# A change to a kernel

A Trainium2 kernel in Tile. Each change is traced through the code before it is run; then its result is given, and at the end why.

## The inputs

From the reference program:

~~~python
D_MODEL = 1024
BATCH = 1
SEQ = 1024
DEPTH = 1
GRID_W = 64
CTX_LEN = 256
N_FOURIER_GROUPS = 4
FOURIER_GROUP_W = 128
FOURIER_W = N_FOURIER_GROUPS * FOURIER_GROUP_W
N_HEADS = 8
QK_NOPE = 64
QK_ROPE = 32
HEAD_QK = QK_NOPE + QK_ROPE
V_DIM = 64
Q_LORA = 256
KV_LORA = 128
MLA_W = N_HEADS * V_DIM
N_BRANCH = 2
D_FF = 4 * D_MODEL
D_IN = FOURIER_W + Q_LORA + KV_LORA + QK_ROPE + N_BRANCH * D_MODEL
ROPE_THETA = 10000.0
Q_BLOCK = 128
EPS = 1e-6
DEPTH_2 = 2
N_MEM = 256
D_MAIN = D_MODEL
N_POOL_GROUPS = 4
POOL_WINDOWS = (2, 4, 8, 16)
POOL_GROUP = D_MAIN // N_POOL_GROUPS
FOX_HEADS = 16
FOX_HEAD_DIM = D_MAIN // FOX_HEADS
MEM_HEADS = 4
MEM_HEAD_DIM = 128
D_MEM = MEM_HEADS * MEM_HEAD_DIM
D_MIX = D_MAIN + D_MEM
D_IN_2 = 2 * D_MIX
N_A = DEPTH_2 // 2
N_B = DEPTH_2 - N_A
ALPHA = (2 * DEPTH_2) ** 0.25
BETA = (8 * DEPTH_2) ** -0.25
LN_EPS = 1e-5
_drawn_inputs = setup_inputs
def setup_inputs(seed=0):
    out = dict(first_inputs(seed))
    for name, value in second_inputs(seed + 1).items():
        if name != "x":
            out[name + "_2"] = value
    return out
def setup_inputs(seed=0):
    import zlib
    import numpy as np
    out = dict(_drawn_inputs(seed))
    spreads = {}
    factors = {'ctx': 8.0,
     'c_ctx': 6.529,
     'norm1_g': 7.826,
     'b_gate': 8.0,
     'q_norm_g': 8.0,
     'w_qb': 3.868,
     'kv_norm_g': 8.0,
     'q_gain': 8.0,
     'k_gain': 8.0,
     'mem_2': 3.037,
     'w_mem_kv_2': 2.868,
     'pool_scale_2': 3.3}
    for name, (base, spread) in spreads.items():
        noise = np.random.default_rng([zlib.crc32(name.encode()), seed]).standard_normal(out[name].shape)
        drawn = base * np.exp(spread * noise) if base else spread * noise
        out[name] = __import__('jax').numpy.asarray(drawn.astype(out[name].dtype))
    for name, factor in factors.items():
        out[name] = (out[name] * factor).astype(out[name].dtype)
    return out
~~~

## The kernel

This version passes the check below. Parts that the changes do not touch are left out, as marked.

~~~python
import math
from collections import deque
from contextlib import ExitStack
import numpy as np
import concourse.bass as bass
import concourse.tile as tile
from concourse import mybir
from concourse._compat import with_exitstack
F32 = mybir.dt.float32
F32R = mybir.dt.float32r
AF = mybir.ActivationFunctionType
ALU = mybir.AluOpType
AX = mybir.AxisListType
PSUM = bass.MemoryType.PSUM
DRAM = bass.MemoryType.DRAM
S = 1024
D = 1024
KD = 8
NCTX = 256
NMEM = 256
FW = 512
QL = 256
KVL = 128
RP = 32
HQ = 96
NH = 8
NK = S + NCTX
DFF = 4096
FH = 16
FD = 64
MH = 4
DMIX = 1536
KMIX = 12
WINDOWS = (2, 4, 8, 16)
ALPHA = 4.0 ** 0.25
EPS = 1e-6
LN_EPS = 1e-5
NEG = -(2.0 ** 100)
AHEAD = 2
C_RATE = 10.0
RAWB = 9
D_GATES = 2
MLA_RATE = 2.0
FOX_RATE = 3.5
PB = 5
LAST_RATE = 4.0
MEM_RATE = 12.0
QKB = 4
FOX_DELAY = 0.45
class Filler:
    def __init__(self):
        self.queue = deque()
        self.rate = 0.0
        self.owed = 0.0
    def add(self, *gens):
        self.queue.extend(gens)
    def deal(self, weight):
        self.owed += self.rate * weight
        while self.owed >= 1.0 and self.queue:
            self.owed -= 1.0
            self.one()
    def one(self):
        try:
            next(self.queue[0])
        except StopIteration:
            self.queue.popleft()
    def drain(self, until=lambda: False):
        while self.queue and not until():
            self.one()
        self.owed = 0.0
# ... lines 71 to 79 left out
):
# ... lines 81 to 85 left out
    def pool(name, bufs=1, space=None, side=None):
        kw = dict(name=name, bufs=bufs)
        if space is not None:
            kw["space"] = space
        if side is not None:
            kw["side"] = side
        if space is not DRAM:
            kw["reuse_waits"] = "tile"
        return tc.tile_pool(**kw)
    const = ctx.enter_context(pool("const"))
    wst = ctx.enter_context(ExitStack())
    wp = wst.enter_context(pool("wp"))
    ps = ctx.enter_context(pool("ps", space=PSUM))
    dr = ctx.enter_context(pool("dr", space=DRAM))
    W_RAW, W_SPL = 2, 3
    PS_S, PS_F = 3, 2
    def ps_s():
        return ps.tile([128, 512], F32, tag="s", name="ps_s", bufs=PS_S)
    def ps_f():
        return ps.tile([128, 512], F32, tag="f", name="ps_f", bufs=PS_F)
    def ps_t():
        return ps.tile([128, 512], F32, tag="t", name="ps_t", bufs=2)
    def ps_o():
        return ps.tile([128, 512], F32, tag="o", name="ps_o", bufs=1)
    def dram(name, shape, dt=F32):
        return dr.tile(list(shape), dt, name=name)
    def f(ap):
        return ap.bitcast(F32)
    def act_split(hi, lo, src):
        nc.scalar.copy(out=hi, in_=src)
        nc.vector.tensor_tensor(out=lo, in0=src, in1=f(hi), op=ALU.subtract)
    def dve_split(hi, lo, src):
        nc.vector.tensor_copy(out=hi, in_=src)
        nc.vector.tensor_tensor(out=lo, in0=src, in1=f(hi), op=ALU.subtract)
    def wload(ap, wp=wp, wide=1024, spl=None):
        p, a, b = ap.shape
        raw = wp.tile([128, wide], F32, tag="wraw", name="wraw", bufs=W_RAW)
        hi = wp.tile([128, wide], F32R, tag="whi", name="whi", bufs=spl or W_SPL)
        lo = wp.tile([128, wide], F32R, tag="wlo", name="wlo", bufs=spl or W_SPL)
        n = a * b
        nc.sync.dma_start(out=raw[:, :n].rearrange("p (a b) -> p a b", a=a), in_=ap)
        nc.scalar.copy(out=hi[:, :n], in_=raw[:, :n])
        nc.vector.tensor_tensor(out=lo[:, :n], in0=raw[:, :n], in1=f(hi[:, :n]), op=ALU.subtract)
        return (hi[:, :n].rearrange("p (a b) -> p a b", a=a), lo[:, :n].rearrange("p (a b) -> p a b", a=a))
    def wcols(w2d, c0, n, k0=0, k1=None, wp=wp):
        k1 = w2d.shape[0] // 128 if k1 is None else k1
        return wload(w2d[k0 * 128:k1 * 128, c0:c0 + n].rearrange("(k p) f -> p k f", p=128), wp)
    def mm3(o, lh, ll, rh, rl, first, last):
        nc.tensor.matmul(o, lhsT=lh, rhs=rh, start=first, stop=False)
        nc.tensor.matmul(o, lhsT=lh, rhs=rl, start=False, stop=False)
        nc.tensor.matmul(o, lhsT=ll, rhs=rh, start=False, stop=last)
    def half_of(x_, k, h, n=512):
        return x_[h][:, k, 0:n] if isinstance(x_, list) else x_[:, k, h * 512:h * 512 + n]
    def proj(w, xs, nk, n, halves=(0, 1), m0=0, m1=128, psf=ps_s):
        for h in halves:
            o = psf()
            for k in range(nk):
                mm3(o[:m1 - m0, :n], w[0][:, k, m0:m1], w[1][:, k, m0:m1],
                    half_of(xs[0], k, h, n), half_of(xs[1], k, h, n), k == 0, k == nk - 1)
            yield o
    def gproj(w, xs, nk, n, evict, halves=(0, 1)):
        for h in halves:
            o = ps_f()
            for k in range(nk):
                rh, rl = half_of(xs[0], k, h, n), half_of(xs[1], k, h, n)
                for i, (a, b) in enumerate(((w[0], rh), (w[0], rl), (w[1], rh))):
                    nc.tensor.matmul(o[:, :n], lhsT=a[:, k, :], rhs=b, start=(k == 0 and i == 0), stop=(k == nk - 1 and i == 2))
                    yield
            evict(h, o)
    def gblocks(items):
        w = items[0][0]()
        for i, (_, body) in enumerate(items):
            nxt = items[i + 1][0]() if i + 1 < len(items) else None
            yield from body(w)
            w = nxt
    filler = Filler()
    ident = const.tile([128, 128], F32, name="ident")
    nc.sync.dma_start(out=ident, in_=t_ident)
    def after(inst, other):
        tc.add_manual_dep(inst.ins, other.ins.name, mybir.DependencyInfo(mybir.DependencyClass.NoSync, mybir.DependencyReason.DATA),
                          reason="order")
    def transpose(o, i):
        return nc.tensor.transpose(o, i, ident[:i.shape[0], :i.shape[0]])
    identr = const.tile([128, 128], F32R, name="identr")
    nc.scalar.copy(out=identr, in_=ident)
    ones2 = const.tile([128, 2], F32, name="ones2")
    nc.vector.memset(ones2, 1.0)
    mhalf = const.tile([128, 16], F32, name="mhalf")
    nc.vector.memset(mhalf, -0.5)
    maskr = const.tile([128, 128], F32R, name="maskr")
    cnt = const.tile([128, 4, 16], F32, name="cnt")
    def pow_mhalf(o, i, n):
        nc.gpsimd.tensor_tensor(out=o, in0=i, in1=mhalf[:, :n], op=ALU.pow)
    cols = const.tile([128, 96], F32, name="cols")
    cols2 = const.tile([128, 43], F32, name="cols2")
    C_C, C_CC, C_N1, C_N2, C_BG, C_AB = 0, 8, 16, 24, 32, 48
    C_QN, C_KN, C_LG, C_LB, C_PS = 0, 2, 3, 19, 35
    qgb = const.tile([128, HQ], F32, name="qgb")
    kgb = const.tile([128, HQ], F32, name="kgb")
    sc2 = const.tile([128, KD, 2], F32, name="sc2")
    modc = const.tile([128, 48], F32, name="modc")
    modx = const.tile([128, 32], F32, name="modx")
    a1x = const.tile([128, KD], F32, name="a1x")
    a1c = const.tile([128, KD], F32, name="a1c")
    a2x = const.tile([128, KD], F32, name="a2x")
    xtst = ExitStack()
    xp = xtst.enter_context(pool("xt"))
    rows = xp.tile([96, 128], F32, name="rows")
    rows2 = xp.tile([43, 128], F32, name="rows2")
# ... lines 195 to 197 left out
    sg = xp.tile([128, 16], F32, name="sgc")
# ... lines 199 to 221 left out
    psch = const.tile([128, KD], F32, name="psch")
# ... lines 223 to 236 left out
    def rms_cols(pool_, src, width, eps):
        junk = pool_.tile([128, D], F32, tag="junk", name="junk", bufs=1)
        ss = pool_.tile([128, 1], F32, tag="ss", name="ss", bufs=4)
        nc.scalar.activation(out=junk[:, :width], in_=src, func=AF.Square, accum_out=ss)
        r = pool_.tile([128, 1], F32, tag="rr", name="rr", bufs=4)
        nc.vector.tensor_scalar(out=r, in0=ss, scalar1=1.0 / width, scalar2=eps, op0=ALU.mult, op1=ALU.add)
        pow_mhalf(r, r, 1)
        return r
    hst = ctx.enter_context(ExitStack())
    hp = hst.enter_context(pool("hp", side="right"))
    hx = [hp.tile([128, KD, S], F32R, name=f"hx{i}") for i in range(2)]
    cst = ExitStack()
    hcp = cst.enter_context(pool("hcp", side="right"))
    hc = [hcp.tile([128, KD, NCTX], F32R, name=f"hc{i}") for i in range(2)]
# ... lines 251 to 253 left out
    def ada_block(jb, fast):
        acc = ps_s()
        da = None
        if fast:
            da = xp.tile([128, 512], F32, tag="da", name="da", bufs=2)
        for kk in range(2):
            aw = xp.tile([128, 4, 512], F32, tag="aw", name="aw", bufs=3)
# ... lines 261 to 269 left out
        ab = cols[:, C_AB + 4 * jb:C_AB + 4 * jb + 4]
        def fin(tt, src):
            nc.vector.tensor_tensor(out=mv[:, tt, c4], in0=src, in1=ab, op=ALU.add)
            if jb >= 2:
                j0 = 4 * (jb - 2)
                nc.vector.scalar_tensor_tensor(out=a1[tt][:, j0:j0 + 4], in0=mv[:, tt, c4], scalar=1.0,
                                               in1=cols[:, C_N1 + j0:C_N1 + j0 + 4], op0=ALU.add, op1=ALU.mult)
        def rest():
            mr = xp.tile([2, 512], F32, tag="mr", name="mr", bufs=2)
            nc.vector.tensor_copy(out=mr, in_=acc[:2, :])
            t = ps_t()
            for m in range(4):
                transpose(t[:, 2 * m:2 * m + 2], mr[:, m * 128:(m + 1) * 128])
            for tt in range(1 if fast else 0, 2):
                fin(tt, t[:, 0:8].rearrange("p (m t) -> p t m", t=2)[:, tt, :])
# ... lines 285 to 291 left out
    def load_x(src, t, key):
        xt = xp.tile([128, D], F32, tag="xt", name="xt", bufs=8)
        nc.sync.dma_start(out=xt, in_=src[t * 128:(t + 1) * 128, :])
        r = rms_cols(xp, xt, D, EPS)
        nc.vector.tensor_scalar(out=xt, in0=xt, scalar1=r, scalar2=None, op0=ALU.mult)
        xts[key, t] = xt
    def modulated(key, t0, nt, dst, k, tt):
        p = ps_t()
        for t in range(nt):
            transpose(p[:, t * 128:(t + 1) * 128], xts[key, t0 + t][:, k * 128:(k + 1) * 128])
        n = nt * 128
        hf = xp.tile([128, 512], F32, tag="hf", name="hf", bufs=2)
        nc.scalar.activation(out=hf[:, :n], in_=p[:, :n], func=AF.Identity,
                             scale=a1[tt][:, k:k + 1], bias=sh1[tt][:, k:k + 1])
        (act_split if k % 2 else dve_split)(dst[0][:, k, t0 * 128:t0 * 128 + n], dst[1][:, k, t0 * 128:t0 * 128 + n], hf[:, :n])
# ... lines 307 to 329 left out
    qlt = [qt_p.tile([128, 2, S], F32R, name=f"qlt{i}") for i in range(2)]
    kvt = [qt_p.tile([128, NK], F32R, name=f"kvt{i}") for i in range(2)]
    krt = qt_p.tile([128, 10, RP], F32, name="krt")
    with pool("low") as lp:
        wl = [lp.tile([128, KD, 416], F32R, name=f"wl{i}") for i in range(2)]
        for kk in range(4):
            raw = wp.tile([128, 1024], F32, tag="wraw", name="wlr", bufs=W_RAW)[:, :832].rearrange("p (a b) -> p a b", a=2)
            nc.sync.dma_start(out=raw, in_=w_in0[kk * 256:(kk + 1) * 256, FW:FW + 416].rearrange("(k p) f -> p k f", p=128))
            act_split(wl[0][:, 2 * kk:2 * kk + 2, :], wl[1][:, 2 * kk:2 * kk + 2, :], raw)
        def low(src, nt, t0, has_q):
            c0 = 0 if has_q else QL
            n = 416 - c0
            for g in range(0, nt, 4):
                m = min(4, nt - g)
                lts = []
                for t in range(g, g + m):
# ... lines 346 to 349 left out
                    lt = lp.tile([128, 384], F32, tag="lt", name="lt", bufs=6)
# ... lines 351 to 358 left out
                for j in ((0, 1, 2) if has_q else (2,)):
# ... lines 360 to 362 left out
                    hf = lp.tile([128, 512], F32, tag="hf2", name="hf2", bufs=2)
# ... lines 364 to 375 left out
    hb = const.tile([128, 16], F32, name="hb")
    nc.vector.tensor_scalar(out=hb, in0=cols[:, C_BG:C_BG + 16], scalar1=0.5, scalar2=None, op0=ALU.mult)
    def gate_item(m):
        def evict(h, o):
            sg = gst.tile([128, 512], F32, tag="sg", name="sg", bufs=2)
            nc.scalar.activation(out=sg, in_=o, func=AF.Tanh, scale=0.5, bias=hb[:, m:m + 1])
            nc.sync.dma_start(out=d_sg[m, :, h * 512:(h + 1) * 512], in_=sg)
        return (lambda: wcols(w_in0, 928 + m * 128, 128)), (lambda w: gproj(w, hx, KD, 512, evict))
    def gates(n):
        m0 = gate_next[0]
        gate_next[0] += n
        return gblocks([gate_item(m) for m in range(m0, m0 + n)])
    with pool("qk") as qp:
        rope = qp.tile([128, 8, 2, RP], F32, name="rope")
        nc.sync.dma_start(out=rope, in_=t_rope)
        tabs = []
        for nm, gb in (("q", qgb), ("k", kgb)):
            gt = qp.tile([128, 9, HQ], F32, name=f"gt{nm}")
            st = qp.tile([128, 8, RP], F32, name=f"st{nm}")
            nc.vector.tensor_copy(out=gt, in_=gb.rearrange("p (o e) -> p o e", o=1).to_broadcast([128, 9, HQ]))
            nc.vector.tensor_tensor(out=gt[:, 0:8, 64:96], in0=gt[:, 0:8, 64:96], in1=rope[:, :, 0, :], op=ALU.mult)
            gsw = qp.tile([128, RP], F32, name=f"gsw{nm}")
# ... lines 398 to 405 left out
        krg = qp.tile([128, 10, RP], F32, name="krg")
        krt2 = qp.tile([128, 8, RP], F32, tag="rtmp", name="krt2", bufs=2)
# ... lines 408 to 416 left out
        def bch(r, n):
            return r.rearrange("p (h o) -> p h o", o=1).to_broadcast([128, NH, n])
        def normed_q(raw, r, t, mine):
# ... lines 420 to 422 left out
            tmp = qp.tile([128, NH, RP], F32, tag="rtmp", name="rtmp", bufs=2)
# ... lines 424 to 434 left out
        def behind(inst, mine):
            if newest[0] is not mine:
                after(inst, newest[0])
        def head_rstd(sq, extra):
            ss = qp.tile([128, NH], F32, tag="hss", name="hss", bufs=4)
            newest[0] = nc.vector.tensor_reduce(out=ss, in_=sq, axis=AX.X, op=ALU.add)
            if extra is not None:
                nc.vector.tensor_scalar(out=ss, in0=ss, scalar1=extra, scalar2=None, op0=ALU.add)
            nc.vector.tensor_scalar(out=ss, in0=ss, scalar1=1.0 / HQ, scalar2=EPS, op0=ALU.mult, op1=ALU.add)
            pow_mhalf(ss, ss, NH)
            return ss
        def fourier_item(m):
            def evict(h, o):
                sg = gst.tile([128, 512], F32, tag="sg", name="fts", bufs=2)
                nc.scalar.copy(out=sg, in_=o)
                nc.sync.dma_start(out=d_ft[m, :, h * 512:(h + 1) * 512], in_=sg)
            return (lambda: wcols(w_in0, m * 128, 128)), (lambda w: gproj(w, hx, KD, 512, evict))
        def emit_t(raws, dst, t0, h):
            n = len(raws) * 128
            p = ps_t()
            for i, r in enumerate(raws):
                transpose(p[:HQ, i * 128:(i + 1) * 128], r[:, h, :])
            hi = qp.tile([HQ, 512], F32R, tag="thi", name="thi", bufs=2)
            lo = qp.tile([HQ, 512], F32R, tag="tlo", name="tlo", bufs=2)
            act_split(hi[:, :n], lo[:, :n], p[:HQ, :n])
            nc.sync.dma_start(out=dst[0][h, :, t0:t0 + n], in_=f(hi[:, :n]))
            nc.sync.dma_start(out=dst[1][h, :, t0:t0 + n], in_=f(lo[:, :n]))
        wk = wload(w_kvb[0].rearrange("p (a f) -> p a f", a=1), spl=W_SPL)
        krs = qp.tile([128, 10], F32, name="krs")
        for t in range(10):
            kj = qp.tile([128, RP], F32, tag="kj", name="kj", bufs=2)
            nc.scalar.activation(out=kj, in_=krt[:, t, :], func=AF.Square, accum_out=krs[:, t:t + 1])
        def key_tile(t):
            raw = qp.tile([128, NH, HQ], F32, tag="raw", name="raw", bufs=RAWB)
            sq = qp.tile([128, NH, HQ], F32, tag="sq", name="sq", bufs=2)
            vt = qp.tile([128, NH, 128], F32R, tag="vt", name="vt", bufs=2)
# ... lines 471 to 489 left out
        def query_weights():
            for i in range(2):
                wr = wp.tile([128, 1024], F32, tag="wraw", name="wqr", bufs=W_RAW)[:, :768].rearrange("p (a b) -> p a b", a=2)
                nc.sync.dma_start(out=wr, in_=w_qb[0, :, i * 384:(i + 1) * 384].rearrange("(k p) f -> p k f", p=128))
                wq.append([qp.tile([128, 2, 384], F32R, name=f"wq{i}{j}") for j in range(2)])
                act_split(wq[i][0], wq[i][1], wr)
        def query_tile(t):
            raw = qp.tile([128, NH, HQ], F32, tag="raw", name="raw", bufs=RAWB)
            sq = qp.tile([128, NH, HQ], F32, tag="sq", name="sq", bufs=2)
# ... lines 499 to 517 left out
        tiles = [(make(t0 + i), gi) for gi, (make, _, t0, n) in enumerate(groups) for i in range(n)]
# ... lines 519 to 539 left out
    def load_head(h, qh, kh, vt):
        for i in range(2):
            nc.sync.dma_start(out=f(qh[i]), in_=d_q[i][h])
            nc.sync.dma_start(out=f(kh[i]), in_=d_k[i][h])
        nc.sync.dma_start(out=f(vt), in_=d_v[:, :, h, :])
    def head_tiles(p, b):
        return ([p.tile([HQ, S], F32R, name=f"q{b}{i}") for i in range(2)],
                [p.tile([HQ, NK], F32R, name=f"k{b}{i}") for i in range(2)],
                p.tile([128, 10, 128], F32R, name=f"v{b}"))
# ... lines 549 to 552 left out
    with pool("fou") as fp:
        cs = [fp.tile([128, 256], F32R, name=f"cs{i}") for i in range(2)]
        csr = wp.tile([128, 1024], F32, tag="wraw", name="csr", bufs=W_RAW)[:, :256]
        nc.sync.dma_start(out=csr, in_=t_cs)
        act_split(cs[0], cs[1], csr)
        tb = [fp.tile([128, 4, 1024], F32R, name=f"tb{i}") for i in range(2)]
        for j in range(4):
            tr = wp.tile([128, 1024], F32, tag="wraw", name="tr", bufs=W_RAW)
# ... lines 561 to 564 left out
        for g in range(4):
            ft = fp.tile([128, S], F32, tag="ft", name="ft", bufs=1)
            nc.sync.dma_start(out=ft, in_=d_ft[g])
            sd = fp.tile([128, 512], F32, tag="sd", name="sd", bufs=1)
            vh = fp.tile([128, 1024], F32R, tag="vh", name="vh", bufs=1)
            vl = fp.tile([128, 1024], F32R, tag="vl", name="vl", bufs=1)
            v = fp.tile([128, 1024], F32, tag="v", name="v", bufs=1)
# ... lines 572 to 577 left out
            for m in range(2):
# ... lines 579 to 583 left out
                uh = fp.tile([128, 4, 256], F32R, tag="uh", name="uh", bufs=2)
                ul = fp.tile([128, 4, 256], F32R, tag="ul", name="ul", bufs=2)
                ut = fp.tile([128, 4, 256], F32, tag="v", name="ut", bufs=1)
                d13 = fp.tile([128, 256], F32, tag="d13", name="d13", bufs=1)
# ... lines 588 to 595 left out
            fm = [fp.tile([128, S], F32R, tag=f"fm{i}", name=f"fms{i}", bufs=1) for i in range(2)]
# ... lines 597 to 607 left out
    def mem_kv(mp):
        memt = [mp.tile([128, KD, NMEM], F32R, name=f"memt{i}") for i in range(2)]
        mraw = []
        for t in range(2):
            r = wp.tile([128, D], F32, tag="wraw", name="mraw", bufs=W_RAW)
# ... lines 613 to 622 left out
        def key_item(l, h):
            def evict(_, o):
                mk = [mp.tile([128, NMEM], F32R, tag=f"mk{i}", name=f"mk{i}", bufs=2) for i in range(2)]
                act_split(mk[0], mk[1], o[:, :NMEM])
                for i in range(2):
                    nc.sync.dma_start(out=d_mk[l][i][:, h, :], in_=f(mk[i]))
            return (lambda: wcols(w_mem_kv_2[l], h * 128, 128)), (lambda w: gproj(w, memt, KD, NMEM, evict, (0,)))
        def value_items(l):
            o2 = []
            def body(kk, w):
# ... lines 633 to 641 left out
                if kk == 3:
                    for t in range(2):
                        mvt = [mp.tile([128, 512], F32R, tag=f"mv{i}", name=f"mv{i}", bufs=1) for i in range(2)]
# ... lines 645 to 653 left out
    def attention(ap_, half, passes, nkeys, scale, diag, vblk, vparts, dh, finish, pbufs=3):
# ... lines 655 to 658 left out
        def scores():
            den.append(ap_.tile([128, 4, 4], F32, tag="den", name="den", bufs=3))
            for qi in range(4):
# ... lines 662 to 665 left out
                mx = ap_.tile([128, 4], F32, tag="mx", name="mx", bufs=4)
# ... lines 667 to 679 left out
                nm = ap_.tile([128, 1], F32, tag="nm", name="nm", bufs=4)
# ... lines 681 to 688 left out
                for ci, (a, b) in enumerate(chunks):
                    if diag:
                        p = ap_.tile([128, b - a], F32, tag=f"p{i}{ci}", name="p", bufs=1)
                    else:
                        p = ap_.tile([128, b - a], F32, tag=f"p{ci}", name="p", bufs=PB + ci)
# ... lines 694 to 698 left out
        def weights_t(j):
            q0 = max(0, j - 4 * half) if diag else 0
            t = ps_t()
            for qi in range(q0, 4):
                transpose(t[:, qi * 128:(qi + 1) * 128], pts[qi][j // 4][:, j % 4 * 128:j % 4 * 128 + 128])
            hi = ap_.tile([128, 512], F32R, tag="phi", name="phi", bufs=pbufs)
            lo = ap_.tile([128, 512], F32R, tag="plo", name="plo", bufs=pbufs)
            sl = slice(q0 * 128, 512)
            act_split(hi[:, sl], lo[:, sl], t[:, sl])
            return hi, lo, sl
        def reciprocals():
            rc = ap_.tile([128, 4], F32, tag="rc", name="rc", bufs=2)
# ... lines 711 to 715 left out
            rbs = ap_.tile([128, 4, 128], F32, tag="rb", name="rb", bufs=1)
# ... lines 717 to 720 left out
            rb = ap_.tile([128, 512], F32, tag="rbt", name="rbt", bufs=2)
# ... lines 722 to 760 left out
    def fold_out(ap_, o, rb, dst_dram):
        lo = ap_.tile([64, 512], F32, tag="olo", name="olo", bufs=1)
        nc.scalar.copy(out=lo, in_=o[64:128, :])
        nc.vector.tensor_tensor(out=lo, in0=o[0:64, :], in1=lo, op=ALU.add)
        nc.vector.tensor_tensor(out=lo, in0=lo, in1=rb[0:64, :], op=ALU.mult)
        nc.sync.dma_start(out=dst_dram, in_=lo)
    with pool("mla") as ap_:
        mla_t.append(head_tiles(ap_, 1))
        def ada_cols(g):
            acc = ap_.tile([128, 512], F32, tag="acc", name="acc", bufs=1)
            for k in range(KD):
                aw = ap_.tile([128, 512], F32, tag="aw", name="aw2", bufs=2)
# ... lines 773 to 786 left out
        def both(a, b):
            for _ in a:
                next(b, None)
                yield
            for _ in b:
                pass
        def late_part():
            m0 = gate_next[0]
            def ada_all():
                for g in range(8):
                    yield from ada_cols(g)
            yield from gblocks([gate_item(m) for m in range(m0, m0 + 2)])
            yield from both(gblocks([gate_item(m) for m in range(m0 + 2, 16)]), ada_all())
            hst.close()
            with pool("memp", side="right") as mp:
                yield from mem_kv(mp)
        filler.rate = MLA_RATE
        filler.add(late_part())
        def mla_units():
            for h in range(NH):
                qh, kh, vt = mla_t[h % 2]
                def fin(half, o, rb, h=h):
                    fold_out(ap_, o, rb, d_at[h // 2, (h % 2) * 64:(h % 2) * 64 + 64, half * 512:(half + 1) * 512])
                for half in range(2):
                    if half and h + 1 < NH:
                        load_head(h + 1, *mla_t[(h + 1) % 2])
                    yield 0.0, attention(ap_, half, ((qh[0], kh[0]), (qh[0], kh[1]), (qh[1], kh[0])), NK, HQ ** -0.5, False,
                                         lambda j, vt=vt: (vt[:, j, :],), 1, 64, fin)
# ... lines 815 to 822 left out
    def tok_bcast(np_, cols4):
        rb = np_.tile([128, 4, 128], F32, tag="rb4", name="rb4", bufs=1)
        nc.vector.tensor_copy(out=rb, in_=cols4.rearrange("p (t o) -> p t o", o=1).to_broadcast([128, 4, 128]))
        t = ps_t()
        for i in range(4):
            transpose(t[:, i * 128:(i + 1) * 128], rb[:, i, :])
        o = np_.tile([128, 512], F32, tag="bc", name="bc", bufs=2)
        nc.scalar.copy(out=o, in_=t)
        return o
    def tok_sum(s_):
        t = ps_t()
        for i in range(4):
            nc.tensor.matmul(t[:, 2 * i:2 * i + 2], lhsT=s_[:, i * 128:(i + 1) * 128], rhs=ones2, start=True, stop=True)
        return t[:, 0:8].rearrange("p (t o) -> p t o", o=2)[:, :, 0]
    def rstd_half(np_, src, h, eps):
        acc = np_.tile([128, 512], F32, tag="sqa", name="sqa", bufs=1)
        for k in range(KD):
            sl = src[:, k, h * 512:(h + 1) * 512]
            if k == 0:
                nc.scalar.activation(out=acc, in_=sl, func=AF.Square)
                continue
            sq = np_.tile([128, 512], F32, tag="sq", name="sq2", bufs=2)
            nc.scalar.activation(out=sq, in_=sl, func=AF.Square)
            nc.vector.tensor_tensor(out=acc, in0=acc, in1=sq, op=ALU.add)
        s_ = tok_sum(acc)
        r = np_.tile([128, 4], F32, tag="r4", name="r4", bufs=4)
        nc.vector.tensor_scalar(out=r, in0=s_, scalar1=1.0 / D, scalar2=eps, op0=ALU.mult, op1=ALU.add)
        pow_mhalf(r, r, 4)
        return tok_bcast(np_, r)
    m0st.close()
    gst_.close()
    xst = ctx.enter_context(ExitStack())
    xrp = xst.enter_context(pool("xr", side="right"))
    xr = xrp.tile([128, KD, S], F32, name="xr")
    def load_sg(tp, m):
        sg = tp.tile([128, S], F32, tag="sga", name="sga", bufs=2)
        nc.sync.dma_start(out=sg, in_=d_sg[m])
        return sg
    with pool("fmp", side="right") as tp:
        fm = [tp.tile([128, 4, S], F32R, name=f"fm{i}") for i in range(2)]
# ... lines 863 to 865 left out
        for m2 in range(4):
            w = wcols(w_fourier[0], m2 * 256, 256)
            for mm in range(2):
                m = 2 * m2 + mm
# ... lines 870 to 876 left out
    for h in range(2):
        for i in range(2):
            y[i].append(yp.tile([128, KD, 512], F32R, tag=f"y{i}{h}", name=f"y{i}{h}"))
    w2st = ExitStack()
    w2p = w2st.enter_context(pool("w2p"))
    with pool("atp") as tp:
        at = [tp.tile([128, 4, S], F32R, name=f"at{i}") for i in range(2)]
        for j in range(4):
            for h in range(2):
                sl = slice(h * 512, (h + 1) * 512)
                a = tp.tile([128, 512], F32, tag="ar", name="ar", bufs=2)
                nc.sync.dma_start(out=a, in_=d_at[j][:, sl])
                act_split(at[0][:, j, sl], at[1][:, j, sl], a)
        for m2 in range(4):
            w = wcols(w_mla_o[0], m2 * 256, 256)
            for mm in range(2):
                m = 2 * m2 + mm
                sg = load_sg(tp, 8 + m)
                for h, o in enumerate(proj(w, at, 4, 512, m0=mm * 128, m1=mm * 128 + 128)):
                    sl = slice(h * 512, (h + 1) * 512)
                    nc.vector.scalar_tensor_tensor(out=sg[:, sl], in0=sg[:, sl], scalar=1.0, in1=o, op0=ALU.add, op1=ALU.mult)
                    nc.vector.tensor_tensor(out=sg[:, sl], in0=xr[:, m, sl], in1=sg[:, sl], op=ALU.add)
                    act_split(y[0][h][:, m, :], y[1][h][:, m, :], sg[:, sl])
    hid_p = [w2st.enter_context(pool("hid0"))]
    with pool("xt2") as xp:
        def w_out_block(ws, h, ms, onto=True):
            for m in ms:
                (o,) = proj(ws[m % 4], y, KD, 512, halves=(h,))
                sl = xr[:, m, h * 512:(h + 1) * 512]
                if onto:
                    nc.vector.scalar_tensor_tensor(out=sl, in0=o, scalar=g1[:, m:m + 1], in1=sl, op0=ALU.mult, op1=ALU.add)
                else:
                    nc.scalar.activation(out=sl, in_=o, func=AF.Copy, scale=g1[:, m:m + 1])
        ws = [wcols(w_out[0], m * 128, 128, wp=(w2p if m % 2 else wp)) for m in range(4)]
        w_out_block(ws, 0, range(4), False)
        for g in range(2):
            xts = []
            for t in range(4):
                xt = xp.tile([128, D], F32, tag="xt", name="xt2", bufs=4)
                nc.sync.dma_start(out=xt, in_=x2d[(4 * g + t) * 128:(4 * g + t + 1) * 128, :])
                xts.append(xt)
            for k in range(KD):
                p = ps_t()
                for t in range(4):
                    transpose(p[:, t * 128:(t + 1) * 128], xts[t][:, k * 128:(k + 1) * 128])
                sl = xr[:, k, g * 512:(g + 1) * 512]
                if g == 0 and k < 4:
                    nc.vector.tensor_tensor(out=sl, in0=sl, in1=p, op=ALU.add)
                else:
                    nc.scalar.copy(out=sl, in_=p)
        w_out_block(ws, 1, range(4))
        ws = [wcols(w_out[0], m * 128, 128, wp=(w2p if m % 2 else wp)) for m in range(4, 8)]
    n2st = ExitStack()
    np_ = n2st.enter_context(pool("n2p"))
    rbs2 = []
    for h in range(2):
        w_out_block(ws, h, range(4, 8))
        rbs2.append(rstd_half(np_, xr, h, EPS))
    with yst:
        h2 = [[], []]
        for h in range(2):
            for i in range(2):
                h2[i].append(yp.tile([128, KD, 512], F32R, tag=f"y{i}{h}", name=f"h2{i}{h}"))
        def modulate2(h):
            for k in range(KD):
                tmp = np_.tile([128, 512], F32, tag="tmp", name="tmp", bufs=3)
                nc.vector.scalar_tensor_tensor(out=tmp, in0=xr[:, k, h * 512:(h + 1) * 512], scalar=a2x[:, k:k + 1], in1=rbs2[h],
                                               op0=ALU.mult, op1=ALU.mult)
                nc.scalar.activation(out=h2[0][h][:, k, :], in_=tmp, func=AF.Identity, bias=sh2[:, k:k + 1])
                nc.vector.scalar_tensor_tensor(out=h2[1][h][:, k, :], in0=tmp, scalar=sh2[:, k:k + 1], in1=f(h2[0][h][:, k, :]),
                                               op0=ALU.add, op1=ALU.subtract)
        def mlp_chunk(cch, dp):
            hid = [dp.tile([128, 2, S], F32R, tag=f"hid{i}", name=f"hid{i}", bufs=1) for i in range(2)]
            wu = [wcols(w_up[0], cch * 256 + j * 128, 128) for j in range(2)]
            def up(j, h):
                (o,) = proj(wu[j], h2, KD, 512, halves=(h,))
                r = dp.tile([128, 512], F32, tag="rl", name="rl", bufs=2)
                nc.scalar.activation(out=r, in_=o, func=AF.Relu)
                nc.vector.tensor_tensor(out=r, in0=o, in1=r, op=ALU.mult)
                act_split(hid[0][:, j, h * 512:(h + 1) * 512], hid[1][:, j, h * 512:(h + 1) * 512], r)
            def down(h):
                for m in range(KD):
                    o = ps_s()
                    for j in range(2):
                        mm3(o, wd[j][0][:, 0, m * 128:(m + 1) * 128], wd[j][1][:, 0, m * 128:(m + 1) * 128],
                            hid[0][:, j, h * 512:(h + 1) * 512], hid[1][:, j, h * 512:(h + 1) * 512], j == 0, j == 1)
                    sl = xr[:, m, h * 512:(h + 1) * 512]
                    nc.vector.scalar_tensor_tensor(out=sl, in0=o, scalar=g2[:, m:m + 1], in1=sl, op0=ALU.mult, op1=ALU.add)
            if cch == 0:
                up(0, 0)
                up(1, 0)
# ... lines 968 to 973 left out
            for j in range(2):
                r0 = cch * 256 + j * 128
                wd.append(wload(w_down[0, r0:r0 + 128, :].rearrange("p (a f) -> p a f", a=1), w2p))
            down(0)
            if cch == 0:
# ... lines 979 to 981 left out
        modulate2(0)
        mlp_chunk(0, hid_p[0])
        n2st.close()
        with pool("hid1") as dp:
            hid_p.append(dp)
            for cch in range(1, DFF // 256):
                mlp_chunk(cch, hid_p[cch % 2])
    w2st.close()
    nc.sync.dma_start(out=cnt, in_=t_cnt)
    with pool("mk") as kp:
        mraw = kp.tile([128, 128], F32, name="mskraw")
        nc.sync.dma_start(out=mraw, in_=t_mask)
        nc.scalar.copy(out=maskr, in_=mraw)
    def silu_gate(gp, o, dst):
        th = gp.tile([128, 512], F32, tag="th", name="th", bufs=1)
        nc.scalar.activation(out=th, in_=o, func=AF.Tanh, scale=0.5)
        nc.vector.scalar_tensor_tensor(out=dst, in0=th, scalar=1.0, in1=o, op0=ALU.add, op1=ALU.mult)
    def mem_units(l, h, q, mp, fin):
        mk = [mp.tile([128, NMEM], F32R, tag=f"mk{i}", name=f"mk{i}", bufs=2) for i in range(2)]
        mvv = [mp.tile([128, 2, 128], F32R, tag=f"mv{i}", name=f"mv{i}", bufs=2) for i in range(2)]
        for i in range(2):
            nc.sync.dma_start(out=f(mk[i]), in_=d_mk[l][i][:, h, :])
            nc.sync.dma_start(out=f(mvv[i]), in_=d_mv[l][i][:, :, h * 128:(h + 1) * 128])
        return [(0.0, attention(mp, half, ((q[0], mk[0]), (q[0], mk[1]), (q[1], mk[0])), NMEM, 128 ** -0.5, False,
                                lambda j: (mvv[0][:, j, :], mvv[1][:, j, :]), 2, 128, fin, 2)) for half in range(2)]
    def mem_head(l, h, xs, mp, fin, psf):
        w = wcols(w_in_2[l], 1024 + h * 128, 128)
        q = [mp.tile([128, S], F32R, tag=f"mq{i}", name=f"mq{i}", bufs=1) for i in range(2)]
        for hf, o in enumerate(proj(w, xs, KD, 512, psf=psf)):
            act_split(q[0][:, hf * 512:(hf + 1) * 512], q[1][:, hf * 512:(hf + 1) * 512], o)
        stream(mem_units(l, h, q, mp, fin))
    x2st = ctx.enter_context(ExitStack())
    xsp = x2st.enter_context(pool("xs"))
    xs = [xsp.tile([128, KD, S], F32R, name=f"xs{i}") for i in range(2)]
# ... lines 1016 to 1020 left out
    def out_acc(ytiles, row0, first, after=None):
# ... lines 1022 to 1036 left out
    np_ = lnst.enter_context(pool("ln"))
    def layer_norm0(h):
        for t in range(4 * h, 4 * h + 4):
            n_ = np_.tile([128, D], F32, tag="n", name="n_", bufs=2)
            st = np_.tile([128, 2, 6], F32, tag="st", name="st0", bufs=2)
# ... lines 1042 to 1048 left out
            ag = np_.tile([128, 2], F32, tag="ag", name="ag0", bufs=2)
            nc.vector.bn_aggr(out=ag, in_=st.rearrange("p a b -> p (a b)"))
            r = np_.tile([128, 1], F32, tag="r", name="r0", bufs=2)
# ... lines 1052 to 1057 left out
            for k2 in range(2):
                p = ps_t()
                hf = np_.tile([128, 4, 128], F32, tag="hf", name="hf0", bufs=2)
# ... lines 1061 to 1066 left out
    with pool("l0m") as lp:
        for h2_ in range(2):
            ym = [lp.tile([128, 2, S], F32R, tag=f"yt{i}", name=f"ym{i}", bufs=1) for i in range(2)]
            for h in range(2 * h2_, 2 * h2_ + 2):
                sg = lp.tile([128, S], F32, tag="sg", name="sgm", bufs=1)
                def fin(half, o, rb, h=h, sg=sg, ym=ym):
                    sl = slice(half * 512, (half + 1) * 512)
                    nc.vector.scalar_tensor_tensor(out=sg[:, sl], in0=sg[:, sl], scalar=0.5, in1=rb, op0=ALU.mult, op1=ALU.mult)
                    nc.vector.tensor_tensor(out=sg[:, sl], in0=o, in1=sg[:, sl], op=ALU.mult)
                    act_split(ym[0][:, h % 2, sl], ym[1][:, h % 2, sl], sg[:, sl])
# ... lines 1077 to 1081 left out
    with pool("l0") as lp:
        for g in range(4):
            wlen = WINDOWS[g]
            pm = [lp.tile([128, 2, S], F32R, tag=f"pm{i}", name=f"pm{i}", bufs=1) for i in range(2)]
            for j in range(2):
                w = wcols(wi, g * 256 + j * 128, 128)
                ub = lp.tile([128, 16 + S], F32, tag="ub", name="ub", bufs=2)
# ... lines 1089 to 1093 left out
                while step < wlen:
                    nxt = lp.tile([128, 16 + S], F32, tag="sb", name="sb", bufs=2)
# ... lines 1096 to 1104 left out
            yt = [lp.tile([128, 2, S], F32R, tag=f"yt{i}", name=f"yt{i}", bufs=1) for i in range(2)]
            sgs = []
            for j in range(2):
                w = wcols(wi, 1536 + g * 256 + j * 128, 128)
                sg = lp.tile([128, S], F32, tag="sg", name="sg2", bufs=2)
# ... lines 1110 to 1125 left out
    def store_v(v2, t, o):
        vt = vsp.tile([128, 8, 128], F32R, tag="vt", name="vt1", bufs=1)
        act_split(vt[:, :, 0:64], vt[:, :, 64:128], o.rearrange("p (h e) -> p h e", h=8))
        nc.sync.dma_start(out=d_fv[:, t, v2 * 8:(v2 + 1) * 8, :], in_=f(vt))
    def fox_v(v2, tg):
        os_ = [ps_s(), ps_s(), ps_f(), ps_f()]
        for kk in range(4):
            w = wcols(w_kv_shared, D + v2 * 512, 512, 2 * kk, 2 * kk + 2)
            for ti in range(4):
                t = 4 * tg + ti
                for k in range(2):
                    kg = 2 * kk + k
                    mm3(os_[ti], xs[0][:, kg, t * 128:(t + 1) * 128], xs[1][:, kg, t * 128:(t + 1) * 128],
                        w[0][:, k, :], w[1][:, k, :], kg == 0, kg == KD - 1)
        for ti in range(4):
            store_v(v2, 4 * tg + ti, os_[ti])
    def fox_gate():
        with pool("fg") as gp:
            wf = gp.tile([128, KD, 16], F32, name="wf")
            wfr = gp.tile([128, KD, 48], F32R, name="wfr")
# ... lines 1146 to 1148 left out
            bf = gp.tile([16, 1], F32, name="bf")
            nc.sync.dma_start(out=bf, in_=b_forget.rearrange("(p o) -> p o", o=1))
            z = gp.tile([16, S], F32, name="z")
            for h in range(2):
# ... lines 1153 to 1157 left out
                zl = gp.tile([16, 512], F32, tag="zl", name="zl", bufs=1)
# ... lines 1159 to 1161 left out
            e = gp.tile([16, S], F32, name="e")
# ... lines 1163 to 1167 left out
            cum = gp.tile([16, S], F32, name="cum")
            nc.vector.tensor_tensor_scan(out=cum, data0=e, data1=z, initial=0.0, op0=ALU.mult, op1=ALU.add)
            nc.vector.tensor_scalar(out=cum, in0=cum, scalar1=-8.0, scalar2=None, op0=ALU.mult)
            ch = [gp.tile([16, S], F32R, name=f"ch{i}") for i in range(2)]
# ... lines 1172 to 1198 left out
    def silu_item(m, gp, sg):
        def evict(h, o):
            silu_gate(gp, o, sg[h])
        return (lambda: wcols(wi, 1536 + m * 128, 128)), (lambda w: gproj(w, xs, KD, 512, evict))
    xfill = Filler()
    with pool("l1m", side="right") as lp:
        def mem_q_item(h, q):
            def evict(hf, o):
                sl = slice(hf * 512, (hf + 1) * 512)
                act_split(q[0][:, sl], q[1][:, sl], o)
            return (lambda: wcols(wi, 1024 + h * 128, 128)), (lambda w: gproj(w, xs, KD, 512, evict))
        def mem_operands(h):
            q = [lp.tile([128, S], F32R, tag=f"mq{i}", name=f"mq{i}", bufs=2) for i in range(2)]
            sg = [lp.tile([128, 512], F32, tag=f"msg{i}", name=f"msg{i}", bufs=2) for i in range(2)]
            return q, sg, [mem_q_item(h, q), silu_item(8 + h, lp, sg)]
        def mem_stream():
# ... lines 1215 to 1218 left out
            for h in range(MH):
                def fin1(half, o, rb, h=h, sg=sg):
                    ot = lp.tile([128, 512], F32, tag="ot", name="ot", bufs=2)
                    nc.vector.scalar_tensor_tensor(out=ot, in0=sg[half], scalar=0.5, in1=rb, op0=ALU.mult, op1=ALU.mult)
                    nc.vector.tensor_tensor(out=ot, in0=o, in1=ot, op=ALU.mult)
                    nc.sync.dma_start(out=d_y[8 + h, :, half * 512:(half + 1) * 512], in_=ot)
# ... lines 1225 to 1238 left out
    def new_heads():
        return [fx.tile([128, S], F32R, name=f"{n}{b}") for n in ("qa", "qb", "ka", "kb") for b in range(2)]
# ... lines 1241 to 1246 left out
    def qk_items(m):
        def evict(is_q, h, o):
            hi = fx.tile([128, 512], F32R, tag="qkh", name="qkh", bufs=QKB)
            lo = fx.tile([128, 512], F32R, tag="qkl", name="qkl", bufs=QKB)
            act_split(hi, lo, o)
            staged.append((is_q, h, hi, lo))
        def item(w2, is_q):
            return (lambda: wcols(w2, m * 128, 128)), (lambda w: gproj(w, xs, KD, 512, lambda h, o: evict(is_q, h, o)))
        return [item(w_kv_shared, False), item(wi, True)]
    def fox_stack(m, b):
        r = slice(b * 64, b * 64 + 64)
        for is_q, h, hi, lo in staged:
            cl = slice(h * 512, (h + 1) * 512)
            if is_q:
                dests = ((qa[b][0:64, cl], hi), (qa[b][64:128, cl], lo), (qb2[b][0:64, cl], hi))
            else:
                dests = ((ka[b][0:64, cl], hi), (ka[b][64:128, cl], hi), (kb2[b][0:64, cl], lo))
            for d_, s_ in dests:
                nc.sync.dma_start(out=f(d_), in_=f(s_[r, :]))
        for i in range(2):
            nc.sync.dma_start(out=f(kb2[b][64 + i:65 + i, :]), in_=d_cum[i][2 * m + b:2 * m + b + 1, :])
    def fox_operands(m):
        sg = [fx.tile([128, 512], F32, tag=f"sg{i}", name=f"sg3{i}", bufs=2) for i in range(2)]
        return sg, qk_items(m) + [silu_item(m, fx, sg)]
    def fox_head(h, sg):
        b = h % 2
        vt = fx.tile([128, 8, 128], F32R, tag="vh", name="vhf", bufs=2)
        nc.sync.dma_start(out=f(vt), in_=d_fv[:, :, h, :])
        r, r2 = slice(b * 64, b * 64 + 64), slice(64 - b * 64, 128 - b * 64)
        def fin(half, o, rb):
            lo = fx.tile([128, 512], F32, tag="olo", name="olo", bufs=1)
            nc.vector.scalar_tensor_tensor(out=sg[half][r, :], in0=sg[half][r, :], scalar=0.5, in1=rb[r, :], op0=ALU.mult, op1=ALU.mult)
            nc.scalar.copy(out=lo[r, :], in_=o[r2, :])
            nc.vector.tensor_tensor(out=lo[r, :], in0=o[r, :], in1=lo[r, :], op=ALU.add)
            nc.vector.tensor_tensor(out=lo[r, :], in0=lo[r, :], in1=sg[half][r, :], op=ALU.mult)
            nc.sync.dma_start(out=d_y[h // 2, r, half * 512:(half + 1) * 512], in_=lo[r, :])
# ... lines 1283 to 1289 left out
    def w_out_mm(o, y, k, cc, start, stop):
        mm3(o, y[0], y[1], wo[k][0][:, cc * 512:(cc + 1) * 512], wo[k][1][:, cc * 512:(cc + 1) * 512], start, stop)
    def load_split(raw, hi, lo, src):
        nc.sync.dma_start(out=raw, in_=src)
        act_split(hi, lo, raw)
    def y_rows(k, n, t):
        return d_y[k:k + n, :, t * 128:(t + 1) * 128].rearrange("k p t -> p k t")
    def last_part():
# ... lines 1298 to 1300 left out
        for k in range(KMIX):
            wo[k] = [wop.tile([128, D], F32R, name=f"wo{k}{i}") for i in range(2)]
        n_raw = [0]
        def raw_tile():
            n_raw[0] += 1
            i = n_raw[0] % 3
            if i == 2:
                return wop.tile([128, 512], F32, tag="raw", name="wraw", bufs=1)
            return fx.tile([128, 512], F32, tag=f"sg{i}", name="wraws", bufs=2)
        for k0 in (8, 0, 4):
            yh = fx.tile([128, 512], F32R, tag="qkh", name="yh0", bufs=QKB)
            yl = fx.tile([128, 512], F32R, tag="qkl", name="yl0", bufs=QKB)
# ... lines 1313 to 1353 left out
    with pool("fin", side="right") as fp:
        def load_y(t):
            yh = fp.tile([128, KMIX, 128], F32R, tag="yh", name="yh", bufs=3)
            yl = fp.tile([128, KMIX, 128], F32R, tag="yl", name="yl", bufs=3)
            for k0 in (8, 0, 4):
                raw = fp.tile([128, 4, 128], F32, tag="yraw", name="yraw", bufs=3)
                load_split(raw, yh[:, k0:k0 + 4, :], yl[:, k0:k0 + 4, :], y_rows(k0, 4, t))
            return [(yh[:, k, :], yl[:, k, :]) for k in range(KMIX)]
        y7 = [fp.tile([128, 1, 128], F32R, name=f"y7{i}") for i in range(2)]
        load_split(fp.tile([128, 1, 128], F32, name="y7raw"), y7[0], y7[1], y_rows(7, 1, 0))
# ... lines 1364 to 1366 left out
        for a in (ln_g_2[0:1, :], ln_b_2[0:1, :], ln_g_2[1:2, :], ln_b_2[1:2, :]):
            v_ = fp.tile([128, D], F32, name=f"vec{len(vecs)}")
# ... lines 1369 to 1373 left out
        for t in range(8):
# ... lines 1375 to 1377 left out
            zt = fp.tile([128, D], F32, tag="zt", name="zt", bufs=3)
# ... lines 1379 to 1381 left out
            st = fp.tile([128, 2, 6], F32, tag="st", name="st", bufs=2)
# ... lines 1383 to 1390 left out
            ag = fp.tile([128, 2], F32, tag="ag", name="ag", bufs=2)
            nc.vector.bn_aggr(out=ag, in_=st.rearrange("p a b -> p (a b)"))
            r = fp.tile([128, 1], F32, tag="rf", name="rf", bufs=2)
# ... lines 1394 to 1399 left out
def _tables():
# ... lines 1401 to 1404 left out
    col = np.tile(np.arange(64, dtype=f32), S // 64)
# ... lines 1406 to 1408 left out
    sign = np.tile(np.repeat([-1.0, 1.0], 8), 2)
# ... lines 1410 to 1416 left out
    k1 = np.arange(4)
# ... lines 1418 to 1427 left out
_INS = [
# ... lines 1429 to 1432 left out
_OUTS = [((1, 1024, 1024), "float32")]
def kernel(**inputs):
# ... lines 1435 to 1439 left out
    for name in _INS:
        a = np.ascontiguousarray(inputs[name])
        arrays[f"in_{name}_dram"] = a
        args.append(nc.dram_tensor(f"in_{name}_dram", a.shape, mybir.dt.from_np(a.dtype), kind="ExternalInput").ap())
    for i, a in enumerate(_tables()):
        arrays[f"table_{i}_dram"] = a
        args.append(nc.dram_tensor(f"table_{i}_dram", a.shape, mybir.dt.from_np(a.dtype), kind="ExternalInput").ap())
    for i, (shape, dtype) in enumerate(_OUTS):
        dt = mybir.dt.from_np(np.dtype(dtype))
        args.append(nc.dram_tensor(f"out_{i}_dram", shape, dt, kind="ExternalOutput").ap())
# ... lines 1450 to 1455 left out
~~~

## The check

Each version is built for the chip and then run in the instruction-level simulator with its race detector on. The run must end, and the outputs must be finite and agree with the reference within bounds. A version can fail by a data race, a semaphore race, a deadlock, NaN or inf, wrong values, a read of memory that it has not written, or a refusal by the build. The simulator fills memory that was never written with NaN and refuses most reads of bytes that still belong to an earlier tile. Tile gives a tile its slot at its first write; tiles of one tag take their slots in the order in which the code first writes them, while other ready work may be reordered; a deadlock over slots is found when the kernel is built. The race detector takes semaphore waits and drains, with what follows from them, as order. Queue order serves between TensorE's matmuls and transposes, except in the row-tile case below; on another engine it does not order a compute instruction's write after an earlier compute instruction's read, whatever the distance. It also counts as data races, when nothing orders them, two engines on one PSUM bank and 32-partition quadrant, reads included; two matmuls from different row tiles of one tiling mode into one bank and quadrant; and two Pool instructions in which different Q7 cores both read or both write the same 16 partitions, the cores being counted from each operand's start partition. A wait on an engine's compute instruction covers its earlier compute instructions. Most reads of SBUF or PSUM bytes last written under another tensor's name are refused, padding included.

## Change 1, to the kernel above

~~~diff
--- before.py
+++ after.py
@@ -117,19 +117,20 @@
     def dve_split(hi, lo, src):
         nc.vector.tensor_copy(out=hi, in_=src)
         nc.vector.tensor_tensor(out=lo, in0=src, in1=f(hi), op=ALU.subtract)
-    def wload(ap, wp=wp, wide=1024, spl=None):
+    def wload(ap, wp=wp, wide=1024, spl=None, pair=None):
         p, a, b = ap.shape
         raw = wp.tile([128, wide], F32, tag="wraw", name="wraw", bufs=W_RAW)
-        hi = wp.tile([128, wide], F32R, tag="whi", name="whi", bufs=spl or W_SPL)
-        lo = wp.tile([128, wide], F32R, tag="wlo", name="wlo", bufs=spl or W_SPL)
+        if pair is None:
+            pair = [wp.tile([128, wide], F32R, tag=f"w{n}", name=f"w{n}", bufs=spl or W_SPL) for n in ("hi", "lo")]
+        hi, lo = pair
         n = a * b
         nc.sync.dma_start(out=raw[:, :n].rearrange("p (a b) -> p a b", a=a), in_=ap)
         nc.scalar.copy(out=hi[:, :n], in_=raw[:, :n])
         nc.vector.tensor_tensor(out=lo[:, :n], in0=raw[:, :n], in1=f(hi[:, :n]), op=ALU.subtract)
         return (hi[:, :n].rearrange("p (a b) -> p a b", a=a), lo[:, :n].rearrange("p (a b) -> p a b", a=a))
-    def wcols(w2d, c0, n, k0=0, k1=None, wp=wp):
+    def wcols(w2d, c0, n, k0=0, k1=None, wp=wp, pair=None):
         k1 = w2d.shape[0] // 128 if k1 is None else k1
-        return wload(w2d[k0 * 128:k1 * 128, c0:c0 + n].rearrange("(k p) f -> p k f", p=128), wp)
+        return wload(w2d[k0 * 128:k1 * 128, c0:c0 + n].rearrange("(k p) f -> p k f", p=128), wp, pair=pair)
     def mm3(o, lh, ll, rh, rl, first, last):
         nc.tensor.matmul(o, lhsT=lh, rhs=rh, start=first, stop=False)
         nc.tensor.matmul(o, lhsT=lh, rhs=rl, start=False, stop=False)
@@ -834,8 +835,8 @@
         for i in range(4):
             nc.tensor.matmul(t[:, 2 * i:2 * i + 2], lhsT=s_[:, i * 128:(i + 1) * 128], rhs=ones2, start=True, stop=True)
         return t[:, 0:8].rearrange("p (t o) -> p t o", o=2)[:, :, 0]
-    def rstd_half(np_, src, h, eps):
-        acc = np_.tile([128, 512], F32, tag="sqa", name="sqa", bufs=1)
+    def sum_squares(np_, src, h):
+        acc = np_.tile([128, 512], F32, tag="sqa", name="sqa", bufs=2)
         for k in range(KD):
             sl = src[:, k, h * 512:(h + 1) * 512]
             if k == 0:
@@ -844,11 +845,13 @@
             sq = np_.tile([128, 512], F32, tag="sq", name="sq2", bufs=2)
             nc.scalar.activation(out=sq, in_=sl, func=AF.Square)
             nc.vector.tensor_tensor(out=acc, in0=acc, in1=sq, op=ALU.add)
+        return acc
+    def rstd_tok(np_, acc, eps):
         s_ = tok_sum(acc)
         r = np_.tile([128, 4], F32, tag="r4", name="r4", bufs=4)
         nc.vector.tensor_scalar(out=r, in0=s_, scalar1=1.0 / D, scalar2=eps, op0=ALU.mult, op1=ALU.add)
         pow_mhalf(r, r, 4)
-        return tok_bcast(np_, r)
+        return r
     m0st.close()
     gst_.close()
     xst = ctx.enter_context(ExitStack())
@@ -901,15 +904,13 @@
     with pool("xt2") as xp:
         def w_out_block(ws, h, ms, onto=True):
             for m in ms:
-                (o,) = proj(ws[m % 4], y, KD, 512, halves=(h,))
+                (o,) = proj(ws[m], y, KD, 512, halves=(h,))
                 sl = xr[:, m, h * 512:(h + 1) * 512]
                 if onto:
                     nc.vector.scalar_tensor_tensor(out=sl, in0=o, scalar=g1[:, m:m + 1], in1=sl, op0=ALU.mult, op1=ALU.add)
                 else:
                     nc.scalar.activation(out=sl, in_=o, func=AF.Copy, scale=g1[:, m:m + 1])
-        ws = [wcols(w_out[0], m * 128, 128, wp=(w2p if m % 2 else wp)) for m in range(4)]
-        w_out_block(ws, 0, range(4), False)
-        for g in range(2):
+        def transposed_x(g):
             xts = []
             for t in range(4):
                 xt = xp.tile([128, D], F32, tag="xt", name="xt2", bufs=4)
@@ -924,14 +925,25 @@
                     nc.vector.tensor_tensor(out=sl, in0=sl, in1=p, op=ALU.add)
                 else:
                     nc.scalar.copy(out=sl, in_=p)
-        w_out_block(ws, 1, range(4))
-        ws = [wcols(w_out[0], m * 128, 128, wp=(w2p if m % 2 else wp)) for m in range(4, 8)]
+        ws = []
+        for m in range(8):
+            pair = None
+            if m in (3, 6):
+                pair = hid_p[0].tile([128, 2, S], F32R, tag=f"hid{m // 4}", name="ws", bufs=1)
+                pair = [pair[:, i, :] for i in range(2)]
+            ws.append(wcols(w_out[0], m * 128, 128, wp=(w2p if m % 2 else wp), pair=pair))
+        w_out_block(ws, 0, range(4), False)
+        transposed_x(0)
+        w_out_block(ws, 0, range(4, 8))
+        transposed_x(1)
     n2st = ExitStack()
     np_ = n2st.enter_context(pool("n2p"))
-    rbs2 = []
-    for h in range(2):
-        w_out_block(ws, h, range(4, 8))
-        rbs2.append(rstd_half(np_, xr, h, EPS))
+    acc = sum_squares(np_, xr, 0)
+    w_out_block(ws, 1, range(2))
+    r = rstd_tok(np_, acc, EPS)
+    w_out_block(ws, 1, range(2, 4))
+    rbs2 = [tok_bcast(np_, r)]
+    w_out_block(ws, 1, range(4, 8))
     with yst:
         h2 = [[], []]
         for h in range(2):
@@ -963,7 +975,9 @@
                     sl = xr[:, m, h * 512:(h + 1) * 512]
                     nc.vector.scalar_tensor_tensor(out=sl, in0=o, scalar=g2[:, m:m + 1], in1=sl, op0=ALU.mult, op1=ALU.add)
             if cch == 0:
+                acc = sum_squares(np_, xr, 1)
                 up(0, 0)
+                rbs2.append(tok_bcast(np_, rstd_tok(np_, acc, EPS)))
                 up(1, 0)
                 modulate2(1)
             else:
~~~

### Trace

1. The diff, in order.
 - `wload` takes `pair`. Without it, tags `whi`/`wlo` are allocated as before; with it, `hi, lo = pair`.
 - `wcols` passes `pair` on.
 - `rstd_half` is split into `sum_squares` (tag `sqa`, now `bufs=2`) and `rstd_tok` (tag `r4`, PSUM tag `t`); `tok_bcast` is called separately.
 - `w_out_block` indexes `ws[m]` instead of `ws[m % 4]`.
 - The x transposes become `transposed_x(g)`, on pool `xt2`, tag `xt`.
 - All eight `w_out` blocks are loaded at once; m=3 and m=6 go to tags `hid0`/`hid1` of pool `hid0`.
 - The block order changes, with rms work for half 0 between blocks of half 1.
 - `mlp_chunk(0)` gains `sum_squares`, `rstd_tok` and `tok_bcast` for half 1.

2. `wload` default path. The comprehension `for n in ("hi", "lo")` has its own scope, and gives tags `whi`, `wlo` with `bufs=spl or W_SPL`. The later `n = a * b` is unaffected. Same tags, sizes and counts as before, so other callers are unchanged.

3. Weight slots, by hand. `wp` serves even m: 0, 2 and 4 take the three `whi`/`wlo` slots (`W_SPL` = 3), and m=6 takes `hid1`, since 6 // 4 = 1. `w2p` serves odd m: 1, 5 and 7 take three slots, and m=3 takes `hid0`, since 3 // 4 = 0. Eight weights are live with no tag needing a fourth slot. Would the load of m=4 block behind something that comes later? It needs the slot of an earlier `w_mla_o` weight, whose last matmul precedes it in the code. No cycle there.

4. `wraw` has two slots in each pool: m=0, 2, then 4, 6 in `wp`; m=1, 3, then 5, 7 in `w2p`. Each raw is released after its ACT copy and its DVE subtract, both of which go to free destinations. So every raw is returned without waiting for any matmul of the block.

5. Pair shapes. The tile is `[128, 2, S]` F32R, 8 KiB; `pair[:, i, :]` is [128, 1024]. With a=8, b=128, n is 1024, so `hi[:, :n]` fills the half exactly, and the rearrange gives [128, 8, 128]. `proj` reads `w[0][:, k, 0:128]` for k up to 7, all written. ACT writes hi and DVE reads hi and writes lo, in SBUF, with aligned 4-byte elements; all partitions start at 0. Legal.

6. Reuse of `hid0`/`hid1`. Question: can chunk 0's `hid` overwrite ws[3] or ws[6] too early, or wait for ever? Their last reads are in `w_out_block(ws, 1, range(2, 4))` and `w_out_block(ws, 1, range(4, 8))`. Both are emitted before `mlp_chunk(0, hid_p[0])`, and the first writes of `hid` come in `up(0, 0)`. Tile makes the new tile wait for all accessors of the old one. The old one's readers depend on nothing in the chunk. `hid` keeps the same shape, so the tag does not grow, and its bytes are written by `act_split` under its own name before being read.

7. The next users of the weight tags. `wu` in chunk 0 takes two `wp` slots, freed by ws[0] and ws[2], which are read in blocks emitted before. `wd` takes `w2p` slots, freed by ws[1], ws[5]. Again only earlier work is waited for.

8. Values in xr, half 0. `w_out_block(ws, 0, range(4), False)` overwrites k=0..3 with o·g1; `transposed_x(0)` adds x for k<4 and copies x for k=4..7; `w_out_block(ws, 0, range(4, 8))` adds onto k=4..7. Every k is x + g1·o, complete before `sum_squares(np_, xr, 0)`.

9. Half 1. `transposed_x(1)` takes the else branch for all k and copies x. The blocks for range(2), range(2, 4) and range(4, 8) then add each m exactly once. `sum_squares(np_, xr, 1)` comes after all of them in the code, so the dependency tracking orders its ACT reads after the DVE writes.

10. `xt` has four slots: trip g=0 uses four, and g=1 waits for the transposes of g=0, emitted earlier. The PE transposes of g=1 wait for loads that wait only for those. `transposed_x` is called only inside the `with`, while `xp` is open. Closed.

11. The rms chain. `sum_squares` starts `acc` with Square at k=0, then adds seven squares. `rstd_tok` sums over partitions, scales by 1/1024, adds EPS, and applies the power on Pool in SBUF. The `r` of half 0 lives across two blocks; `r4` has four slots and only two are ever used. `tok_bcast` writes `rb4` (one slot), transposes, and copies to `bc` (two slots, two results live). PSUM tag `t` has two slots, each freed by a reader emitted right behind it. No third `bc` tile exists.

12. Indexing of `rbs2`. It holds entry 0 when `modulate2(0)` runs. In chunk 0 the append precedes `modulate2(1)`, which reads `rbs2[1]`. Is `np_` still the `n2p` pool? `n2st.close()` follows `mlp_chunk(0, ...)`, and the reassignment of `np_` to pool `ln` is later. `acc` inside `mlp_chunk` is assigned before use in the same branch.

13. Tag y00..y11 reuse. `h2` half 0 is written in `modulate2(0)`, after the reads of y half 0; `h2` half 1 is written in `modulate2(1)`, after the last read of y half 1 in `w_out_block(ws, 1, range(4, 8))`. `up(0, 0)` and `up(1, 0)` read only half 0. The remaining lines of the chunk are partly left out; the printed order gives both halves before its end.

14. Space, in bytes, at n2p's peak. n2p: `sqa` 4096, `sq` 4096, `r4` 128, `rb4` 2048, `bc` 4096, `tmp` 6144, together 20608. Pool `hid1`, which takes this place later, is 16384 + 4096 = 20480, so the peak rises by 128 bytes. The rest: xr 32768, y 65536, `wp` 32768, `w2p` 32768, hid0 20480, printed const about 3808: 188128. The total is 208736 against roughly 212992 by the Trainium skill's SBUF page (224 KiB less 16 KiB scratch). About 4 KiB remains; unprinted const tiles could take some, but only 128 bytes are new at the peak, so the printed sum fits.

15. PSUM: no new tags or banks. `s` with three slots serves `proj`, each freed by its eviction. Bank sharing between PE and ACT or DVE stays within tracked tiles; the Trainium skill's PSUM page calls for ordering by bank, and separate tiles occupy separate banks. The interleaving of `tok_sum` with blocks uses `t`, apart from `s`.

16. Weighing. No step found a fault. The riskiest new access is the write of `hid` over ws[3] and ws[6], closed by the last `w_out_block(ws, 1, range(4, 8))` standing before `mlp_chunk(0, hid_p[0])`. The thinnest margin is the 128-byte rise in SBUF. The forecast is that the version passes.

Verdict before the run: it passes the check (chance of passing: 88 in 100).

### Result

The version passed the check.

## Why change 1 passed

A near version deadlocked:

~~~text
DeadlockException: Deadlock detected!
Tile whi_9035 (needed by I-9038, InstTensorCopy from kernel.py::128) is waiting for a slot of tag 'whi' (without tag= or offset=, a tile's tag is its name) of pool 'wp' (bufs=3); all of that tag's slots are held by whi_9000, whi_9012, whi_9023.
Tile wraw_9661 (needed by I-9664, InstDMACopy from kernel.py::127) is waiting for a slot of tag 'wraw' (without tag= or offset=, a tile's tag is its name) of pool 'wp' (bufs=2); all of that tag's slots are held by wraw_9034, wraw_9655.
[cut]
~~~

From that version to this one:

~~~diff
--- before.py
+++ after.py
@@ -929,5 +929,5 @@
         for m in range(8):
             pair = None
-            if m in (3, 7):
+            if m in (3, 6):
                 pair = hid_p[0].tile([128, 2, S], F32R, tag=f"hid{m // 4}", name="ws", bufs=1)
                 pair = [pair[:, i, :] for i in range(2)]
~~~

The riskiest place is the slot count for eight weights held at once. `w_out_block` runs for half 0 over all eight m, then for half 1, so `ws[0]` is read last in `w_out_block(ws, 1, range(2))`, after half 0 has used `ws[6]`.

Tag `whi` of `wp` has `W_SPL` = 3 slots. `if m in (3, 6):` sends one odd and one even weight to `hid_p[0]`, leaving 0, 2, 4 in `wp` and 1, 5, 7 in `w2p`: three each.

The near version had `(3, 7)`, so `wp` had to take 0, 2, 4 and 6. Its message fits: `whi_9035`, likely m=6, waits while `whi_9000`, `whi_9012`, `whi_9023`, likely m=0, 2, 4, hold all three slots. Half 0 needs `ws[6]` before half 1 gives up `ws[0]`: the `ps_s` tile of half 0's m=6 must be first written ahead of that of half 1's m=0, by the rule that tiles of one tag are first written in code order. That closes the cycle; the message names the waiting tile and holders, not the matmuls. The `wraw` line likely follows: `wraw_9034` stays held by the stuck load.

The deciding rule is the code's slot counts with Tile's tag order. The build found the deadlock, so no program reached a chip.

The trace in hindsight. Step 3 decided it: it placed 0, 2, 4 in `wp` and 1, 5, 7 in `w2p`, with m=3 and m=6 in `hid0` and `hid1`, and found "no tag needing a fourth slot". The near run shows what a fourth does. Step 16 named the `hid` reuse as the riskiest access instead, a place that also held.

The sums in step 14 recount: 20608 for `n2p`, 20480 for `hid1`, 208736 in all. Its unprinted const tiles were an open doubt; the build's acceptance settles that they fit. Steps 12 and 13 touched partly left-out lines of `mlp_chunk`, and the pass settles those too in the simulator.

To carry over. When a change keeps more weights live at once across a reordered pair of loops, count the live tiles per pool and tag against `bufs`, and check whether the first reader of the last one comes before the last reader of the first.
